# A change to a kernel

A Trainium2 kernel in raw Bass. Each change is traced through the code before it is run; then its result is given, and at the end why.

## The inputs

From the reference program:

~~~python
D_MODEL = 1024
BATCH = 1
SEQ = 256
DEPTH = 2
HEAD_DIM = 64
MIX_WIDTH = D_MODEL
GROUP_WIDTH = MIX_WIDTH // 2
N_HEADS = GROUP_WIDTH // HEAD_DIM
CONV_WIDTH = 31
MOBA_BLOCK = 256
MOBA_TOPK = 3
MOBA_Q_CHUNK = 32
NSA_KV_HEADS = 2
NSA_KV_WIDTH = NSA_KV_HEADS * HEAD_DIM
NSA_CMP_LEN = 32
NSA_CMP_STRIDE = 16
NSA_CMP_HIDDEN = 256
NSA_SEL_BLOCK = 64
NSA_TOPN = 16
NSA_WINDOW = 512
NSA_Q_CHUNK = 64
NSA_FORCE = 1e4
SWA_KV_HEADS = 2
SWA_KV_WIDTH = SWA_KV_HEADS * HEAD_DIM
SWA_WINDOW = 128
BAND_Q_BLOCK = 128
EPS = 1e-6
NEG = -1e30
TINY = 1e-30
EVEN_SIZES = (GROUP_WIDTH, GROUP_WIDTH, GROUP_WIDTH, GROUP_WIDTH, GROUP_WIDTH, GROUP_WIDTH, GROUP_WIDTH)
ODD_SIZES = (GROUP_WIDTH, NSA_KV_WIDTH, NSA_KV_WIDTH, NSA_KV_WIDTH, NSA_KV_WIDTH, NSA_KV_WIDTH,
             NSA_KV_WIDTH, 3 * N_HEADS, GROUP_WIDTH, GROUP_WIDTH, SWA_KV_WIDTH, SWA_KV_WIDTH, GROUP_WIDTH)
EVEN_IN = sum(EVEN_SIZES)
ODD_IN = sum(ODD_SIZES)
DEPTH_2 = 1
RET_HEADS = 4
RET_DK = 256
def setup_inputs(seed=0):
    out = dict(first_inputs(seed))
    for name, value in second_inputs(seed + 1).items():
        if name != "x":
            out[name + "_2"] = value
    return out
def setup_inputs(seed=0):
    import zlib
    import numpy as np
    out = dict(_drawn_inputs(seed))
    spreads = {}
    factors = {'norm_g': 4.363,
     'a_conv_b': 3.586,
     'a_ln_g': 8.0,
     'a_ln_b': 8.0,
     'b_qnorm_g': 8.0,
     'b_knorm_g': 8.0,
     'c_qnorm_g': 8.0,
     'c_knorm_cmp_g': 8.0,
     'c_knorm_slc_g': 8.0,
     'c_knorm_win_g': 8.0,
     'c_pos_k': 8.0,
     'c_pos_v': 35.793,
     'c_k_b1': 8.0,
     'c_k_b2': 37.169,
     'c_v_b1': 35.309,
     'c_v_b2': 22.521,
     'd_qnorm_g': 8.0,
     'd_knorm_g': 8.0,
     'd_sinks': 41.216,
     'norm1_g_2': 5.464,
     'ret_gn_g_2': 37.312,
     'ret_gn_b_2': 36.731,
     'norm2_g_2': 17.156,
     'norm_f_g_2': 24.008,
     'rel_bias_2': 27.355}
    for name, (base, spread) in spreads.items():
        noise = np.random.default_rng([zlib.crc32(name.encode()), seed]).standard_normal(out[name].shape)
        drawn = base * np.exp(spread * noise) if base else spread * noise
        out[name] = jnp.asarray(drawn.astype(out[name].dtype))
    for name, factor in factors.items():
        out[name] = (out[name] * factor).astype(out[name].dtype)
    return out
~~~

## The kernel

This version passes the check below. Parts that the changes do not touch are left out, as marked.

~~~python
import numpy as np
import concourse.bass as bass
from concourse import mybir
from contextlib import ExitStack
F32 = mybir.dt.float32
F32R = mybir.dt.float32r
ALU = mybir.AluOpType
ACT = mybir.ActivationFunctionType
AX = mybir.AxisListType
P = 128
S = 256
TT = S // P
D = 1024
KD = D // P
GW = 512
HD = 64
NH = 8
TAPS = 31
# ... lines 19 to 24 left out
UNIT = 2048
NRAW = 4
NHI = 3
NPP = 3
PADW = S + TAPS - 1
# ... lines 30 to 32 left out
HROW = 32
ARENA = 18568
EV = dict(uv=0, ug=512, za=1024, bq=1536, bk=2048, bv=2560, zb=3072)
OD = dict(qc=0, zc=1304, qd=1816, zd=2584)
OD_ONE = dict(kcvc=((512, 256),), kskw=((768, P), (1024, P)), vsvw=((896, P), (1152, P)), vdgt=((2456, P), (1280, 24)),
              kd=((2328, P),))
IN2 = dict(rq=0, rk=1024, rv=2048, rg=4096, ga=10752, gb=11776)
IN2_ATT = 6144
PAIRED = ("qc0", "qc1", "qd0", "qd1", "zc0", "zc1", "zd0", "zd1")
RET_FILL = [x for g in range(AG) for x in ([f"aq{g}_{i}" for i in range(2)], [f"ak{g}_{i}" for i in range(2)])] + \
# ... lines 43 to 50 stand in the diff
BRANCHES = ["wr0"] + [f"wa{i}" for i in range(4)] + [f"wr{i}" for i in range(1, 4)]
def fills_of(fill):
    return list(dict.fromkeys(x.split(".")[0] for items in fill for x in items if x != "/" and x[1] != ":"))
def late(items):
    return [x for x in items if x[:2] == "L:"]
def prompt(items):
    return [x[2:] for x in items if x[:2] == "E:"]
def around(items):
    at = items.index("/") if "/" in items else len(items)
    return items[:at], items[at + 1:]
def group_plan():
    own = lambda names: [(n, [n]) for n in names]
    parts_of = lambda n: [f"{n}a", f"{n}b"] if n[:2] == "ad" else [] if n == "modA" else [n]
    out = own(["uv0", "ug0", "uv1", "ug1"]) + [(f"dl{g}", []) for g in range(AG)]
# ... lines 65 to 73 left out
    rows = lambda n: [(n, [f"{n}a"]), (f"{n}:0", [f"{n}b"]), (f"{n}:1", [f"{n}b"])]
# ... lines 75 to 84 left out
PLAN = group_plan()
GROUPS = [g for g, _ in PLAN]
GROUP_AT = {n: i for i, n in enumerate(GROUPS)}
UNITS_OF = dict(PLAN)
WEIGHTS = list(dict.fromkeys(u for _, us in PLAN for u in us))
WEIGHT_AT = {n: i for i, n in enumerate(WEIGHTS)}
# ... lines 91 to 97 stand in the diff
        b = min(range(2 if g in TWO else NPP), key=lambda x: last.get(x, -1))
        bank[g], uses[g] = b, count.get(b, 0)
        last[b], count[b] = n, uses[g] + 1
    return bank, uses
BANK_OF, USES = take_banks()
def last_in(b, group):
    return [g for g in BANKED[:FILL_AT[group]] if BANK_OF[g] == b][-1]
SPLIT = [u for u in WEIGHTS[WEIGHT_AT["rq0"]:] if u[:2] != "ad"]
SPLIT_AT = {n: i for i, n in enumerate(SPLIT)}
# ... lines 107 to 112 left out
def take_slots(units, slots_of):
    at, before, last = [], [], {}
    for n, u in enumerate(units):
        at.append(min(slots_of(n, u), key=lambda x: last.get(x, -1)))
# ... lines 117 to 120 left out
EARLY = [NRAW + 2 + i for i in range(3)]
ALONE = {u: NRAW + 5 + i for i, u in enumerate(("ad9a", "ad9b", "ad10a", "ad10b", "ad11a", "ad11b"))}
def raw_slots_of(n, u):
    if u in ALONE:
        return [ALONE[u]]
    if u in SPLIT_AT:
        return range(NRAW + sum(n >= WEIGHT_AT[start] for start in RAW_MORE))
    return EARLY if n >= WEIGHT_AT["wo1_0"] else [*range(NRAW), *EARLY]
# ... lines 129 to 135 stand in the diff
            LOADS.remove(_u)
        LOADS.insert(LOADS.index(_before), _u)
def loads_after():
    out, most = {}, -1
    for u in LOADS:
        before = RAW_BEFORE[WEIGHT_AT[u]]
        if before is not None:
            most = max(most, LAST_READ[WEIGHTS[before]])
        elif u in ALONE:
            most = max(most, GROUP_AT["wr3" if u[2] == "1" else "wo1_0"])
        elif u in RAW_MORE:
# ... lines 147 to 150 left out
def raw_target(n):
    return 16 * RAW_AT[:n + 1].count(RAW_AT[n])
# ... lines 153 to 161 left out
ONES_AT = CONV_AT + 4 * TAPS
IDENT_AT = ONES_AT + P
SINKS_AT = IDENT_AT + P
EPS_AT = SINKS_AT + NH
N_COLS = EPS_AT + 1
# ... lines 167 to 202 left out
def mixer_kernel(nc, a, out):
    ctx = ExitStack()
    with ctx:
        sems = {}
        def sem(name):
            if name not in sems:
                sems[name] = ctx.enter_context(nc.semaphore(name))
            return sems[name]
        def sb(name, shape, dt=F32):
            return ctx.enter_context(nc.sbuf_tensor(name, shape, dt))
        def over(name, under, at, shape):
            return nc.alloc_sbuf_tensor_at(name, shape, F32R, offset=nc.lookup_mloc(under).addr + 4 * at)
        def cut(ap, n):
            return ap.rearrange("p (k n) -> p k n", n=n)
# ... lines 217 to 221 left out
        xT = sb("xT", [P, KD, S])
        parts = sb("parts", [P, 2, KD, S], F32R)
        h32 = nc.alloc_sbuf_tensor_at("h32", [P, KD, S], F32, offset=nc.lookup_mloc(parts).addr)
        wide = sb("wide", [P, KD * S])
        cols = sb("cols", [P, N_COLS])
# ... lines 227 to 237 left out
        rstd = sb("rstd", [P, 512])
        q_rstd = sb("q_rstd", [P, 3, 2, 8])
        stat = sb("stat", [P, 3, 20])
        bn = sb("bn", [P, 2, 10])
        tmp = sb("tmp", [P, 2, 512])
        arena = sb("arena", [P, ARENA])
        ones, ident, sinks, eps = (cols[:, at:at + n] for at, n in ((ONES_AT, P), (IDENT_AT, P), (SINKS_AT, NH), (EPS_AT, 1)))
        at = np.cumsum([0] + list(SMALL.values())).tolist()
        halves, kw2, vw2, vb2, rel = (small[:, at[i]:at[i + 1]] for i in range(len(SMALL)))
        kw2, vw2, vb2, rel = cut(kw2, 2 * HD), cut(vw2, HD), vb2[0:NCMP], rel[0:32]
        def place(at, *shape):
# ... lines 249 to 251 left out
            if len(shape) == 2:
                return cut(v, shape[1])
            if len(shape) == 3:
                return v.rearrange("p (a b c) -> p a b c", b=shape[1], c=shape[2])
            return v
        alibi = place(0, NH, S)
        swa = place(2048, NH, S)
        ada_cols = place(11904, 6 * D // HROW)
        silu_c = place(11520, KD, 32)
# ... lines 261 to 272 stand in the diff
        vs, vw, vd = place(L + 2816, 2, P), place(L + 3072, 2, P), place(L + 3328, 2, P)
        gates = place(L + 3584, 2, 24)
        kcn = place(L + 3632, 2 * NCMP)
        vcn = place(L + 3664, P)
        yT1 = place(L + 4232, KD, S)
        kcv = cut(wide[:, 0:512], S)
        pairs = wide[:, 512:1536].rearrange("p (v g t) -> p v g t", v=2, g=2)
        hid_row = cut(wide[:, 1536:2048], 2 * P)
# ... lines 281 to 299 left out
        raw_slots = [raw[:, i] for i in range(NRAW)] + [probT[:, 0:UNIT], arena[:, 16384:16384 + UNIT]] + \
# ... lines 301 to 321 left out
        st = ctx.enter_context(nc.psum_tensor("sums", [P, 512], F32))
        sc = [ctx.enter_context(nc.psum_tensor(f"scores{i}", [P, 512], F32)) for i in range(2)]
# ... lines 324 to 327 left out
        raw_in = [sem(f"raw_in{i}") for i in range(NRAW + 2 + len(EARLY) + len(ALONE))]
# ... lines 329 to 331 left out
        first_in, setup_in = sem("first_in"), sem("setup_in")
        x_in = [sem("x_in0"), sem("x_in1")]
        const_in, rot_in = sem("const_in"), sem("rot_in")
        h_full, h_hi, h_ready = sem("h_full"), sem("h_hi"), sem("h_ready")
        stream_sq = sem("stream_sq")
        norm_sq, norm_sum = sem("norm_sq"), sem("norm_sum")
        norm_var, norm_sqrt, norm_done = sem("norm_var"), sem("norm_sqrt"), sem("norm_done")
        sc_ready, sc_free = sem("sc_ready"), sem("sc_free")
        mx_ready, exp_done, p_ready = sem("mx_ready"), sem("exp_done"), sem("p_ready")
# ... lines 341 to 343 left out
        def col(name, k=0, n=1):
            return cols[:, COL_AT[name][0] + k:COL_AT[name][0] + k + n]
# ... lines 346 to 350 left out
        def evacuated(name):
            return bank_free[BANK_OF[name]], USES[name] + 1
        def free_of(name):
            return bank_free[BANK_OF[name]]
        def squares_of(name, k):
            return 4 * STREAM[name] + (k if name == "xf" else k // 2) + 1
        def norms_before(name):
            return sum(n not in STREAM for n in NORMS[:NORM_AT[name]])
        def rstd_of(name):
            if name in K_NORMS:
                return rstd[:, 320 + 8 * K_NORMS.index(name):][:, 0:8]
            if name in STREAM:
                return stream_rstd
# ... lines 364 to 368 left out
        class Steps:
            def __init__(self, eng, name):
                self.eng, self.sem, self.n = eng, sem(name), 0
            def did(self, ins):
                ins.then_inc(self.sem, 1)
                self.n += 1
            def settle(self):
                self.eng.wait_ge(self.sem, self.n)
# ... lines 377 to 385 stand in the diff
                    sp.wait_ge(proj_ready, LAST_READ[WEIGHTS[before]] + 1)
                elif u[:3] == "ad9":
                    sp.wait_ge(po_free, STEPS_TO["d"])
                elif u[:3] == "ad1":
                    sp.wait_ge(proj_ready, GROUP_AT["wr3"] + 1)
                elif u == RAW_MORE[0]:
                    sp.wait_ge(po_free, STEPS_TO["a"])
                elif u == RAW_MORE[1]:
                    sp.wait_ge(proj_ready, GROUP_AT["wr3"] + 1)
                size = int(np.prod(unit_shape(u)))
                sp.dma_start(raw_slots[RAW_AT[n]][:, 0:size], a["weights"][n][:, 0:size]).then_inc(raw_in[RAW_AT[n]], 16)
                if u == "bq1":
                    sp.dma_start(alibi, a["alibi"]).then_inc(sem("alibi_in"), 16)
                if u == "ug1":
                    for dst, src in ((onehot, a["onehot"]), (linemask, a["linemask"])):
                        sp.dma_start(dst, src).then_inc(sem("line_const_in"), 16)
                if u == "bq0":
                    sp.dma_start(fold, a["fold"]).then_inc(sem("fold_in"), 16)
                if u == "bv1":
                    for dst, src in ((cmp_bias[:], a["cmp_bias"]), (swa, a["swa"])):
                        sp.dma_start(dst, src).then_inc(const_in, 16)
                if u == "wo0_0":
                    for dst, src in ((cos_t[:], a["cos"]), (sin_t[:], a["sin"])):
                        sp.dma_start(dst, src).then_inc(rot_in, 16)
                if u == "rq3":
                    sp.wait_ge(po_free, STEPS_TO["d"])
                    sp.dma_start(decay, a["decay"]).then_inc(sem("decay_in"), 16)
                    sp.dma_start(late_fold, a["fold"]).then_inc(sem("late_fold_in"), 16)
                if u == "wo0_3":
                    sp.wait_ge(sem("line_ready"), 1)
                    sp.dma_start(line_d.rearrange("g h u -> h g u"), line).then_inc(sem("line_out"), 16)
                if u == "kskw":
                    sp.wait_ge(sem("line_out"), 16)
                    sp.dma_start(lines_d, line_d.rearrange("g h u -> (g h u)").unsqueeze(0).broadcast_to([P, AG * AH * LINE])) \
                        .then_inc(sem("lines_out"), 16)
                if u == "rv0a":
                    sp.wait_ge(sem("lines_out"), 16)
                    sp.wait_ge(sem("ada_cols"), ADA_GROUPS - 2)
                    row = AG * AH * LINE
                    skew = bass.AP(lines_d.tensor, P - 1, [[row - 1, P], [LINE, AG * AH], [1, S]])
                    sp.dma_start(dil_bias[:].rearrange("p g h j -> p (g h) j"), skew).then_inc(sem("dil_in"), 16)
# ... lines 427 to 442 left out
        def _(pe):
            state = dict(filled=0, norm=0, head=0, stream=0, lo=-1)
            def begin(name):
                assert state["filled"] <= FILL_AT[name] < state["filled"] + NPP, name
                if USES[name]:
                    pe.wait_ge(bank_free[BANK_OF[name]], USES[name])
                return bank(name)
            def end(last):
                last.then_inc(proj_ready, 1)
                state["filled"] += 1
# ... lines 453 to 480 left out
            def features(name, hi, lo, chunks, wait=None):
# ... lines 482 to 490 left out
                for i, (j, k, whi, wlo, u, in_unit) in enumerate(todo):
# ... lines 492 to 495 left out
                    dst = b[:, S * j:S * j + S]
# ... lines 497 to 503 left out
            def project(name, fresh=None):
                wait = None if fresh is None else lambda k: pe.wait_ge(h_ready, KD * fresh + k + 1)
                u = UNITS_OF[name][0]
                if u not in SPLIT_AT:
                    return plain(name, h32, wait)
                features(name, *h_parts, [[(u, P * j, 0)] for j in range(2)], wait)
# ... lines 510 to 575 left out
            def column_sums(k, first, stop):
                for t in range(TT):
                    at = S * k + P * t
                    last = nc.tensor.matmul(st[:, 2 * t:2 * t + 2], wide[:, at:at + P], ones[:, 0:2], start=first and t == 0,
                                            stop=stop and t == TT - 1)
                return last
            def stream_spread(name):
# ... lines 583 to 586 left out
                last.then_inc(sem("stream_spread"), 1)
# ... lines 588 to 616 left out
            def scores(u):
# ... lines 618 to 620 left out
                elif part == "c" and br == 0:
                    pe.wait_ge(norm_done, NORM_AT["cmp"] + 1)
                elif part != "a":
                    for group in key_groups("kd" if part == "d" else "kskw"):
                        pe.wait_ge(*evacuated(group))
# ... lines 626 to 658 left out
            def mix(u):
# ... lines 660 to 668 left out
                else:
                    for bi in range(2):
# ... lines 671 to 680 left out
                        for i, (v, p) in enumerate(todo):
# ... lines 682 to 685 left out
            def token_sums(chunks, done):
                for c in range(4):
                    last = nc.tensor.matmul(st[:, 0:S], ones[:], chunks[:, c, :], start=c == 0, stop=c == 3)
                last.then_inc(sem(done), 1)
            def between(name):
                if name == "N:kd":
                    spread("sp_kd", 0, 1, "kd")
                elif name[:2] == "ad":
                    ada(name)
# ... lines 695 to 700 stand in the diff
                elif name == "L:sq":
                    pe.wait_ge(sem("ln_sq"), 1)
                    token_sums(cut(wide[:, 1024:2048], S), "ln_sum")
                elif "." in name:
                    chunk(*name.split("."))
                elif name[1] != ":":
# ... lines 707 to 717 stand in the diff
                for u in units[begun:2]:
                    scores(u)
                for i, u in enumerate(units):
                    if i + 2 < len(units):
                        scores(units[i + 2])
                    before, after = around(fill[i])
# ... lines 724 to 746 left out
            def ada(name, silu=silu_c, middle=None):
                b = begin(name)
                for i, u in enumerate(UNITS_OF[name]):
# ... lines 750 to 752 left out
                    pe.wait_ge(raw_in[RAW_AT[n]], raw_target(n))
                    w = cut(raw_slots[RAW_AT[n]], 512)
                    for k in range(4):
                        last = nc.tensor.matmul(b[32 * k:32 * k + 32, :], silu[:, 4 * i + k, :], w[:, k, :],
                                                start=i == 0, stop=i == 1)
                end(last)
# ... lines 759 to 774 stand in the diff
            for g in range(AG):
                b = begin(f"dl{g}")
                end(nc.tensor.matmul(b[0:AH, 0:LINE], rel[:, AH * g:AH * g + AH], onehot[:, g, :], start=True, stop=True))
            project("bq0")
            project("bq1")
            head_sums("bq0")
            project("bk0")
            head_sums("bq1")
            project("bk1")
# ... lines 784 to 792 left out
            pe.wait_ge(*evacuated("bv1"))
            pe.wait_ge(*evacuated(last_in(2, "zb0")))
# ... lines 795 to 804 left out
            def y_of(layer):
                made = [(sem("y_a_ready"), 1), (sem("y_a_ready"), 2), (po_free, 2), (po_free, 4)] if layer == 0 else \
                    [(po_free, STEPS_TO["b"] + 2 * i + 2) for i in range(4)]
                return lambda k: pe.wait_ge(*made[k // 2]) if k % 2 == 0 else None
# ... lines 809 to 823 left out
            def hidden_rows(v, name, group):
                b = begin(group)
                for nb in range(2):
                    n = WEIGHT_AT[f"{name}{nb}"]
                    pe.wait_ge(raw_in[RAW_AT[n]], raw_target(n))
# ... lines 829 to 834 left out
            def hidden_columns(v, name, group):
                pe.wait_ge(*evacuated(group))
# ... lines 837 to 846 left out
            pe.wait_ge(*evacuated("hTk"))
# ... lines 848 to 857 left out
            pe.wait_ge(*evacuated("hTv"))
# ... lines 859 to 863 left out
            end(last)
            scores(PART["c"][0])
            chunk("zc0", "0")
            head_sums("kd")
            scores(PART["c"][1])
            chunk("zc0", "1")
            pe.wait_ge(*evacuated("vsvw"))
            pe.wait_ge(*evacuated("vdgt"))
            pe.wait_ge(*evacuated("vc2"))
# ... lines 873 to 881 stand in the diff
                    plain(f"wo1_{i}", yT1)
            output(1, "x2", product, ("ad8", "ad9"))
            project_two(("rq0", "rq1"), 2)
            pe.wait_ge(sem("ada_cols"), ADA_GROUPS - 2)
            mod_columns("modB", fold, ada_cols, ADA_ONE, ADA_TWO)
            for name in [f"rq{i}" for i in range(2, 4)] + [f"rk{i}" for i in range(4)]:
                project(name)
# ... lines 889 to 896 left out
            for h in range(RH):
                pe.wait_ge(*evacuated(f"rk{h}"))
# ... lines 899 to 908 left out
                pe.wait_ge(*evacuated(f"rv{h}:0"))
                pe.wait_ge(*evacuated(f"rv{h}:1"))
# ... lines 911 to 928 left out
            for n in "qk":
                for i in range(2):
                    pe.wait_ge(*evacuated(f"a{n}2_{i}"))
            scores(PART["a"][0])
            token_rows("av2", lambda: scores(PART["a"][1]))
            for t in range(TT):
                pe.wait_ge(*evacuated(f"av2:{t}"))
# ... lines 936 to 944 left out
            def merged_product(i):
                if i == 0:
                    ready = lambda k: pe.wait_ge(y_ready, 8 + k // 2 + 1)
# ... lines 948 to 969 left out
        def _(act):
# ... lines 971 to 988 left out
            def ready(name, ahead=True):
                if ahead:
                    passing(name)
                act.wait_ge(proj_ready, GROUP_AT[name] + 1)
                return bank(name)
            def copy_out(name, dst, fn=ACT.Copy, scale=1.0):
                b = ready(name)
                nc.scalar.activation(dst, b[:], fn, scale=scale).then_inc(free_of(name), 1)
# ... lines 997 to 1049 left out
            def transposed_out(u, rounds):
                part, step, br, last_br, at, qt, n = UNITS[u]
                m = 3 if part == "a" else 4
                for r in rounds:
# ... lines 1054 to 1060 left out
                    nc.scalar.activation(pT(u, br, r)[0:w, 0:m, :], cut(transposed(u, r)[0:w, 0:P * m], P), ACT.Copy).then_inc(pt_ready, 1)
            two = lambda t, i: fl(t[:, 2 * i:2 * i + 2])
            hi_of = lambda i: fl(parts[:, 0, 2 * i:2 * i + 2])
            def between(name):
                if name[0] == "z":
                    i = int(name[2])
                    dst = tmp[:, i] if name[1] == "a" else \
                        fl((yT0 if name[1] == "b" else yT1)[:, (0 if name[1] == "c" else 4) + 2 * i:][:, 0:2])
                    nc.scalar.activation(dst, ready(name)[:], ACT.Tanh, scale=0.5).then_inc(sem("z_tanh"), 1)
                elif name == "L:centre":
                    act.wait_ge(sem("ln_centred"), 1)
                    nc.scalar.activation(wide[:, 1024:2048], fl(yT0[:, 0:4]), ACT.Square).then_inc(sem("ln_sq"), 1)
                elif name == "L:var":
                    act.wait_ge(sem("ln_var"), 1)
                    nc.scalar.activation(rstd[:, 0:S], rstd[:, 0:S], ACT.Sqrt).then_inc(sem("ln_sqrt"), 1)
                elif name == "L:scale":
                    between("za1")
                    act.wait_ge(sem("ln_scaled"), 1)
                    for c in range(4):
                        nc.scalar.activation(wide[:, 1024 + S * c:1024 + S * c + S], yT0[:, c, :], ACT.Silu, bias=col("a_ln_b", c),
                                             scale=col("a_ln_g", c)).then_inc(sem("ln_silu"), 1)
# ... lines 1082 to 1108 left out
            def narrow_attention(units, fill):
                exps(units[0])
                for i, u in enumerate(units):
# ... lines 1112 to 1117 left out
                        exps(units[i + 1])
                    transposed_out(u, range(key_tiles(u)))
                    for name in late(fill[i]):
                        between(name)
            def operand_high(pieces):
                for i, (dst, src, wait) in enumerate(pieces):
# ... lines 1124 to 1130 stand in the diff
                stream_squares(2 * i, 2 * i + 2, (x_in[i // 2], 16))
            act.dma_start(small[:], a["small"]).then_inc(setup_in, 16)
            root("x0")
# ... lines 1134 to 1142 stand in the diff
            root("bq0")
            head_squares("bk0", fl(bkT[:, 0:2]))
            root("bq1")
            head_squares("bk1", fl(bkT[:, 2:4]))
            root("bk0")
            root("bk1")
# ... lines 1149 to 1151 left out
            narrow_attention(PART["b"], FILL_B)
# ... lines 1153 to 1160 left out
            act.wait_ge(*evacuated("kcvc"))
# ... lines 1162 to 1167 left out
            nc.scalar.activation(vs, values[:, :, 0:P], ACT.Copy).then_inc(sem("vs_ready"), 1)
            nc.scalar.activation(vw, values[:, :, P:2 * P], ACT.Copy).then_inc(free_of("vsvw"), 1)
# ... lines 1170 to 1174 left out
            nc.scalar.activation(vd, b[:, :, 0:P], ACT.Copy).then_inc(sem("vd_ready"), 1)
            root("qc1")
            nc.scalar.activation(gates, b[:, :, P:P + 24], ACT.Sigmoid).then_inc(free_of("vdgt"), 1)
            def hidden_silu(v, group, bias):
# ... lines 1179 to 1181 left out
                last.then_inc(free_of(group), 1)
            def hidden_copy(v, group):
                b = ready(group, v == 0)
                nc.scalar.activation(hid_row[:, v, :], b[:, 0:2 * P], ACT.Copy).then_inc(free_of(group), 1)
# ... lines 1186 to 1190 left out
            nc.scalar.activation(kcn, b[:, 0:30], ACT.Identity, bias=col("c_k_b2")).then_inc(free_of("kc2"), 1)
            act.wait_ge(*evacuated("kc2"))
            act.wait_ge(norm_sum, NORM_AT["cmp"])
# ... lines 1194 to 1223 left out
            for h in range(RH):
# ... lines 1225 to 1230 left out
                for half in range(2):
# ... lines 1232 to 1236 left out
                    last.then_inc(free_of(f"rt{h}_{half}"), 1)
# ... lines 1238 to 1250 left out
            def gained(k):
                nc.scalar.activation(h32[:, k, :], xT[:, k, :], ACT.Copy, scale=col("norm_f_g_2", k)).then_inc(sem("x_gained"), 1)
            for i in range(16):
# ... lines 1254 to 1256 left out
                act.wait_ge(*evacuated(f"f1_{i}"))
                nc.scalar.activation(two(hid_hi, i), tmp[:, i % 2], ACT.Square).then_inc(sem("hid_high"), 1)
# ... lines 1259 to 1265 left out
            for i in range(4):
                act.wait_ge(h_full, KD * 2 + i + 1)
                act.dma_start(out[:, 512 * i:512 * i + 512], wide[:, 512 * i:512 * i + 512]).then_inc(sem("stored"), 16)
            act.wait_ge(sem("stored"), 64)
        @block.vector
        def _(dve):
            own = Steps(dve, "dve_step")
            V = nc.vector
            def ready(name):
                dve.wait_ge(proj_ready, GROUP_AT[name] + 1)
                return bank(name)
            def variance(name):
                n = NORM_AT[name]
                w = NORM_W.get(name, 512)
                dve.wait_ge(norm_sum, n + 1)
                if name in K_NORMS:
                    V.tensor_scalar(rstd_of(name), st[:, 0:8], 1.0 / HD, EPS, ALU.mult, ALU.add).then_inc(norm_var, 1)
                    return
                if n:
                    dve.wait_ge(norm_done, n)
                if name in Q_NORMS:
                    V.tensor_scalar(rstd_of(name), st[:, 0:8], HD * EPS, None, ALU.add).then_inc(norm_var, 1)
                    return
                V.tensor_scalar(rstd[:, 0:w], st[:, 0:w], 1.0 / HD, EPS, ALU.mult, ALU.add).then_inc(norm_var, 1)
            def inverse(name, w):
                dve.wait_ge(norm_sqrt, NORM_AT[name] + 1)
                own.did(V.reciprocal(rstd[:, 0:w], rstd[:, 0:w]))
                own.settle()
            def stream_norm(name, gain, shift=None):
                n = STREAM[name]
                split = shift is not None
                def low(k):
                    dve.wait_ge(h_hi, KD * (n - 2) + k + 1)
                    h, hi = wide[:, S * k:S * k + S], parts[:, 0, k, :].bitcast(F32)
                    V.scalar_tensor_tensor(parts[:, 1, k, :], h, mod[:, shift + k:shift + k + 1], hi, ALU.add, ALU.subtract) \
                        .then_inc(h_ready, 1)
                dve.wait_ge(norm_sqrt, NORM_AT[name] + 1)
                V.reciprocal(stream_rstd, stream_rstd).then_inc(norm_var, 1)
                dve.wait_ge(sem("stream_spread"), n + 1)
                spread = st[:, S:2 * S]
                if name == "xf":
                    for i in range(4):
                        dve.wait_ge(sem("x_gained"), 2 * i + 2)
                        V.tensor_tensor(cut(wide[:, 512 * i:512 * i + 512], S), h32[:, 2 * i:2 * i + 2],
# ... lines 1310 to 1316 stand in the diff
                        low(k)
                V.tensor_copy(bn[:, 0, 9:10], stream_rstd[:, 0:1]).then_inc(norm_done, 1)
            def head_norm_end(name, src, dst, gain):
                if name in COLUMNS:
                    dve.wait_ge(norm_sqrt, NORM_AT[name] + 1)
                    if name in Q_NORMS:
                        dve.wait_ge(*evacuated(src))
                    V.reciprocal(rstd_of(name), rstd_of(name)).then_inc(norm_done, 1)
# ... lines 1325 to 1327 left out
                dve.wait_ge(*evacuated(src))
                V.scalar_tensor_tensor(dst, dst, col(gain), rstd[:, 0:w], ALU.mult, ALU.mult).then_inc(norm_done, 1)
            def keys_out(group, src, dst, gain):
                dve.wait_ge(*evacuated(src))
                b = ready(group)
                V.scalar_tensor_tensor(dst, b[:, 0:dst.shape[-1]], col(gain), dst, ALU.mult, ALU.mult).then_inc(free_of(group), 1)
            def score_max(u):
# ... lines 1335 to 1339 left out
                if part != "a":
                    dve.wait_ge(norm_done, NORM_AT[f"{'bq' if part == 'b' else 'q' + part}{at}"] + 1)
                if part == "a":
                    for g in range(AG):
                        ins = V.tensor_tensor_reduce(out=e[:, g, 0:n], in0=sc[g // 2][:, S * (g % 2):S * (g % 2) + n],
                                                     in1=dil_bias[:, g, at, S - n:S], scale=1.0, scalar=-3e38,
                                                     op0=ALU.add, op1=ALU.max, accum_out=s[:, g:g + 1])
                    ins.then_inc(sc_free, 1)
                    dve.wait_ge(sc_free, u + 1)
                    V.tensor_reduce(s[:, 4:5], s[:, 0:3], AX.X, ALU.max, negate=True).then_inc(mx_ready, 1)
                    return
                for i in range(4):
# ... lines 1352 to 1355 left out
                    ins = V.scalar_tensor_tensor(e[:, i, 0:n], sc[f][:, S * bi:S * bi + n],
                                                 q_rstd[:, "bcd".index(part), at, i8:i8 + 1], bias, ALU.mult, ALU.add)
                    if i < 3:
                        own.did(ins)
                    else:
                        ins.then_inc(sc_free, 1)
                own.settle()
                dve.wait_ge(sc_free, u + 1)
# ... lines 1364 to 1381 stand in the diff
                m = 1 if part == "a" else 4
                dve.wait_ge(exp_done, u + 1)
                if part == "d":
                    own.did(V.tensor_tensor(s[:, 8:12], s[:, 8:12], s[:, 12:16], ALU.add))
                    own.settle()
                if part == "c" and br == 0:
                    own.did(V.tensor_scalar(s[:, 8:8 + m], s[:, 8:8 + m], 1e-30, None, ALU.max))
                    own.settle()
                own.did(V.reciprocal(s[:, 8:8 + m], s[:, 8:8 + m]))
                own.settle()
                if part == "a":
                    V.tensor_scalar(e[:, 0:AG, 0:n], e[:, 0:AG, 0:n], s[:, 8:9], None, ALU.mult).then_inc(p_ready, 1)
# ... lines 1394 to 1400 left out
            def mixed_out(u):
# ... lines 1402 to 1411 left out
                dve.wait_ge(*evacuated(gate))
                y = y[:, c + 2 * at:c + 2 * at + 2, P * qt:P * qt + P]
                V.scalar_tensor_tensor(y, cut(po[:, 0:S], P), 0.5, y, ALU.mult, ALU.mult).then_inc(po_free, 1)
            def gate_out(name):
# ... lines 1416 to 1421 left out
                V.scalar_tensor_tensor(t, t, 1.0, bank(name)[:], ALU.add, ALU.mult).then_inc(free_of(name), 1)
            def ada_out(name, flip=ada_flip, table=ada_cols, first=0):
                g = int(name[2:]) - first
                V.transpose(flip, ready(name)[:]).then_inc(free_of(name), 1)
                dve.wait_ge(*evacuated(name))
                V.tensor_copy(table[:, 16 * g:16 * g + 16], cut(flip, HROW)[:, :, 0]).then_inc(sem("ada_cols"), 1)
                state["cols"] = state.get("cols", 0) + 1
                dve.wait_ge(sem("ada_cols"), state["cols"])
            def mod_out(name, lo, hi):
                b = cut(ready(name)[:, 0:4 * (hi - lo)], 4)
                for c in range(4):
                    rows = slice(HROW * c, HROW * c + HROW)
                    ins = V.tensor_tensor(mod[rows, lo:hi], b[rows, :, c], col("b_ada_2", lo, hi - lo)[rows], ALU.add)
                    if c < 3:
                        own.did(ins)
                ins.then_inc(free_of(name), 1)
                own.settle()
                dve.wait_ge(*evacuated(name))
            def between(name):
# ... lines 1441 to 1449 left out
                elif name == "L:centre":
# ... lines 1451 to 1453 left out
                    V.tensor_tensor(y_a, y_a, every(rstd[:, 0:S]), ALU.subtract).then_inc(sem("ln_centred"), 1)
                elif name == "L:var":
                    dve.wait_ge(sem("ln_sum"), 1)
                    dve.wait_ge(sem("ln_centred"), 1)
                    V.tensor_scalar(rstd[:, 0:S], st[:, 0:S], 1.0 / GW, EPS, ALU.mult, ALU.add).then_inc(sem("ln_var"), 1)
                elif name == "L:scale":
# ... lines 1460 to 1462 left out
                    V.tensor_tensor(y_a, y_a, every(rstd[:, 0:S]), ALU.mult).then_inc(sem("ln_scaled"), 1)
                elif name[:2] == "rg":
                    i = int(name[2])
                    y = fl(yretT[:, 2 * i:2 * i + 2])
                    dve.wait_ge(*evacuated(f"rt{i // 2}_{i % 2}"))
                    dve.wait_ge(*evacuated(name))
                    V.tensor_tensor(y, y, tmp[:, i % 2], ALU.mult).then_inc(sem("rg_done"), 1)
# ... lines 1470 to 1505 left out
            def operand_low(pieces):
                for dst, src, hi in pieces:
                    state["y"] += 1
                    dve.wait_ge(y_hi, state["y"])
                    V.tensor_tensor(dst, src, hi.bitcast(F32), ALU.subtract).then_inc(y_ready, 1)
# ... lines 1511 to 1525 stand in the diff
            def taps(i, lo, hi):
                for tap in range(lo, hi):
                    for c in (2 * i, 2 * i + 1):
                        y, h = yT0[:, c, :], hpad[:, c, tap:tap + S]
                        if tap == 0:
                            own.did(V.tensor_scalar(y, h, conv_col(c, 0), col("a_conv_b", c), ALU.mult, ALU.add))
                        else:
                            dve.wait_ge(own.sem, own.n - 1)
                            own.did(V.scalar_tensor_tensor(y, h, conv_col(c, tap), y, ALU.mult, ALU.add))
# ... lines 1535 to 1537 left out
            for g in range(AG):
                b = ready(f"dl{g}")
                V.tensor_tensor(line[:, g, :], b[0:AH, 0:LINE], linemask[:, g, :], ALU.add).then_inc(free_of(f"dl{g}"), 1)
            for g in range(AG):
                dve.wait_ge(*evacuated(f"dl{g}"))
            V.tensor_copy(bn[0:AH, 1, 9:10], line[:, 0, 0:1]).then_inc(sem("line_ready"), 1)
# ... lines 1544 to 1564 left out
            V.tensor_copy(bn[:, 1, 9:10], yT0[:, 0, 0:1]).then_inc(sem("conv_done"), 1)
            score_max(PART["b"][1])
            def conv_end():
                for c in range(2):
# ... lines 1569 to 1571 left out
                    dve.wait_ge(*evacuated(f"za{c}"))
# ... lines 1573 to 1576 left out
            def fold_squares(name, i):
                if i < 3:
                    dve.wait_ge(stream_sq, squares_of(name, 2 * i + 1))
                    a, b = (wide[:, S * k:S * k + S] for k in (2 * i, 2 * i + 1))
                    V.tensor_tensor(a, a, b, ALU.add).then_inc(sem("sq_folded"), 1)
            def residual(layer):
                for i in range(4):
                    b = ready(f"wo{layer}_{i}")
                    x = fl(xT[:, 2 * i:2 * i + 2])
                    V.tensor_tensor(x, b[:], x, ALU.add).then_inc(free_of(f"wo{layer}_{i}"), 1)
# ... lines 1587 to 1597 left out
            for v, pos in enumerate(("c_pos_k", "c_pos_v")):
                for g in range(2):
                    src = pairs[:, v, g, :]
# ... lines 1601 to 1668 left out
            for name in BRANCHES:
# ... lines 1670 to 1673 left out
                gate, dst = (gaT, mT) if name[1] == "r" else (gbT, gbT)
# ... lines 1675 to 1681 left out
            def gated_residual(names, per, gate):
                for i, name in enumerate(names):
                    b = ready(name)
                    for j in range(per):
                        k = per * i + j
                        ins = V.scalar_tensor_tensor(xT[:, k, :], b[:, S * j:S * j + S], mod[:, gate + k:gate + k + 1], xT[:, k, :],
# ... lines 1688 to 1738 left out
def lay_out(inputs):
    v = {n: np.asarray(inputs[n]) for n in inputs}
    tiles = lambda w: w.reshape(-1, P, w.shape[-1]).transpose(1, 0, 2).reshape(P, -1)
    def unit(u):
# ... lines 1743 to 1770 left out
        if u[:2] == "wo":
            src, c = (v["w_out"][0] if u[2] == "0" else v["w_o_2"][0]), 0
        elif u[:2] == "f1":
            src, c, i = v["w_ff1_2"][0], 0, int(u[3:])
        elif u[:2] in EV:
            src, c = v["e_w_in"][0], EV[u[:2]]
        elif u[:2] in IN2:
            src, c = v["w_in_2"][0], IN2[u[:2]]
        else:
            src, c = v["w_in_2"][0], IN2_ATT + 1536 * int(u[2]) + 512 * "qkv".index(u[1])
        return tiles(src[:, c + 256 * i:c + 256 * i + 256])
    weights = np.zeros((len(WEIGHTS), P, UNIT), np.float32)
    for n, u in enumerate(WEIGHTS):
        part = unit(u)
# ... lines 1785 to 1793 left out
    small = [(p[:, None] // HD == p[None, :] // HD).astype(np.float32), kw2, tiles(v["c_v_w2"][0]),
             np.broadcast_to(np.tile(v["c_v_b2"].reshape(HD), 2), (P, 2 * HD)), rel]
# ... lines 1796 to 1809 left out
~~~

## The check

Each version is built for the chip and then run in the instruction-level simulator with its race detector on. The run must end, and the outputs must be finite and agree with the reference within bounds. A version can fail by a data race, a semaphore race, a deadlock, NaN or inf, wrong values, a read of memory that it has not written, or a refusal by the build. The simulator fills memory that was never written with NaN and refuses most reads of bytes that still belong to an earlier tile.

## Change 1, to the kernel above

~~~diff
--- before.py
+++ after.py
@@ -43,8 +43,8 @@
     [[f"av{g}"] for g in range(AG)]
 FILL_B = [x.split() for x in ("zb1 ad0 L:mean E:zb0", "za0 L:sq E:zb1 E:ad0 L:centre", "za1 E:za0 L:var", "ad1 L:scale")]
 FILL_CD = [x.split() for x in (
-    "N:kd E:zc0", "zc1.0 E:kd", "zc1.1", "ad4 E:zc1", "zd0.0 E:ad4", "zd0.1", "ad5 E:zd0", "zd1.0 E:ad5", "zd1.1", "ad6 E:zd1",
-    "E:ad6", "modA", "ad7 E:modA", "E:ad7", "", "")]
+    "N:kd E:zc0", "zc1.0 E:kd", "zc1.1", "modA E:zc1", "ad4 E:modA", "zd0.0 E:ad4", "", "zd0.1", "ad5 E:zd0", "E:ad5", "zd1.0",
+    "zd1.1", "ad6 E:zd1", "ad7 H:wo1_0 E:ad6", "H:wo1_1 E:ad7", "")]
 HEAD_B, HEAD_CD = ["bv1", "sp_bk1", "zb0"], ["vc2", "zc0", "sp_kd"]
 GATED = [f"rg{i}" for i in range(8)] + [f"ga{i}" for i in range(4)] + [f"gb{i}" for i in range(4)]
 FILL_A = [[GATED[2 * i], "/", GATED[2 * i + 1]] for i in range(8)]
@@ -91,7 +91,7 @@
 LAST_READ = {u: max(i for i, (_, us) in enumerate(PLAN) if u in us) for u in WEIGHTS}
 BANKED = [g for g in GROUPS if f"{g}:1" not in GROUP_AT]
 FILL_AT = {n: i for i, n in enumerate(BANKED)}
-TWO = {"zb0", "zc0", "sp_kd", *fills_of(FILL_B), *fills_of(FILL_CD)}
+TWO = {"zb0", "zc0", "sp_kd", "wo1_0", "wo1_1", *fills_of(FILL_B), *fills_of(FILL_CD)}
 def take_banks():
     bank, uses, last, count = {}, {}, {}, {}
     for n, g in enumerate(BANKED):
@@ -129,7 +129,7 @@
 RAW_AT, RAW_BEFORE = take_slots(WEIGHTS, raw_slots_of)
 HI_AT, HI_BEFORE = take_slots(SPLIT, lambda n, u: range(NHI + sum(n >= SPLIT_AT[start] for start in HI_MORE)))
 LOADS = [u for u in WEIGHTS if u not in ("ad8a", "ad8b", "ad9a", "ad9b", "ad10a", "ad10b", "ad11a", "ad11b")]
-for _us, _before in ((("rq0", "rq1"), "wo1_0"), (("rq2",), "wo1_3"), (("ad8a", "ad8b", "ad9a", "ad9b"), "rq3"),
+for _us, _before in ((("rq0", "rq1"), "wo1_2"), (("rq2",), "wo1_3"), (("ad8a", "ad8b", "ad9a", "ad9b"), "rq3"),
                      (("ad10a", "ad10b", "ad11a", "ad11b"), "f1_2")):
     for _u in _us:
         if _u in LOADS:
@@ -261,12 +261,13 @@
         fold = place(11776, P)
         late_fold, late_cols, late_flip = sq[:, 0:P], rstd[:, S:S + HROW], wide[:, 0:512]
         late_silu = cut(sq[:, P:P + S], HROW)
-        stream_rstd = rstd[:, 352:356]
+        stream_rstd, no_sinks = rstd[:, 352:356], rstd[:, 360:368]
         line = arena[0:AH, 10240:10240 + AG * LINE].rearrange("p (g u) -> p g u", g=AG)
         L = 12288
         bqT, bkT, bv = place(L, 4, S), place(L + 1024, 4, S), place(L + 2048, 2, GW)
         hpad = place(L + 3072, 4, PADW)
         yT0 = place(L + 4232, KD, S)
+        x_scaled = yT0
         u_val = cut(wide[:, 0:1024], S)
         qcT, qdT = place(L, 4, S), place(L + 1024, 4, S)
         ksT, kwT, kdT = place(L + 2048, S), place(L + 2304, S), place(L + 2560, S)
@@ -377,9 +378,11 @@
         block = ctx.enter_context(nc.Block())
         @block.sync
         def _(sp):
-            for i in range(2):
+            for i, half_in in enumerate((sem("uv0_half"), raw_in[RAW_AT[0]])):
+                at = slice(UNIT // 2 * i, UNIT // 2 * (i + 1))
                 sp.dma_start(xT[:, 4 * i:4 * i + 4], cut(a["x"], S)[:, 4 * i:4 * i + 4]).then_inc(x_in[i], 16)
-            for u in LOADS:
+                sp.dma_start(raw_slots[RAW_AT[0]][:, at], a["weights"][0][:, at]).then_inc(half_in, 16)
+            for u in LOADS[1:]:
                 n = WEIGHT_AT[u]
                 before = RAW_BEFORE[n]
                 if before is not None:
@@ -695,6 +698,8 @@
                 elif name == "modA":
                     pe.wait_ge(sem("ada_cols"), ADA_ONE // 4)
                     mod_columns(name, fold, ada_cols, 0, ADA_ONE)
+                elif name[:2] == "H:":
+                    output_half(name[2:], 0, yT1, y_of(1))
                 elif name == "L:mean":
                     pe.wait_ge(sem("conv_done"), 1)
                     token_sums(yT0[:, 0:4], "ln_mean")
@@ -707,11 +712,11 @@
                     project(name)
             def output_half(name, half, y, piece):
                 plain(name, y, piece, range(KD // 2 * half, KD // 2 * (half + 1)), fresh=half == 0, done=half == 1)
-            def chunk(name, j):
+            def chunk(name, j, src=h32):
                 b, c = begin(name) if j == "0" else bank(name), P * int(j)
                 w = whole(name)
                 for k in range(KD):
-                    last = nc.tensor.matmul(b[:, 2 * c:2 * c + S], w[:, k, c:c + P], h32[:, k, :], start=k == 0, stop=k == KD - 1)
+                    last = nc.tensor.matmul(b[:, 2 * c:2 * c + S], w[:, k, c:c + P], src[:, k, :], start=k == 0, stop=k == KD - 1)
                 if c + P == unit_shape(name)[1]:
                     end(last)
             def attention(units, fill, begun=0):
@@ -759,16 +764,28 @@
             def mod_columns(name, folding, table, lo, hi):
                 b = begin(name)
                 end(nc.tensor.matmul(b[:, 0:4 * (hi - lo)], folding, table[:, 4 * lo:4 * hi], start=True, stop=True))
+            def first_unit(name):
+                b = begin(name)
+                w = cut(raw_slots[RAW_AT[0]], 256)
+                pe.wait_ge(sem("uv0_half"), 16)
+                for k in range(KD):
+                    pe.wait_ge(sem("x_scaled"), k + 1)
+                    if k == KD // 2:
+                        pe.wait_ge(raw_in[RAW_AT[0]], raw_target(0))
+                    for j in range(2):
+                        last = nc.tensor.matmul(b[:, S * j:S * j + S], w[:, k, P * j:P * j + P], x_scaled[:, k, :],
+                                                start=(k, j) == (0, 0), stop=(k, j) == (KD - 1, 1))
+                end(last)
+            first_unit("uv0")
             pe.wait_ge(first_in, 16)
-            for k in range(KD):
-                pe.wait_ge(stream_sq, squares_of("x0", k))
-                last = column_sums(k, k == 0, k == KD - 1)
-            last.then_inc(norm_sum, 1)
+            pe.wait_ge(sem("x0_folded"), 1)
+            column_sums(0, True, True).then_inc(norm_sum, 1)
             state["norm"] += 1
+            chunk("ug0", "0", x_scaled)
             stream_spread("x0")
-            project("uv0", fresh=0)
-            for name in ("ug0", "uv1", "ug1"):
-                project(name)
+            chunk("ug0", "1", x_scaled)
+            project("uv1", fresh=0)
+            project("ug1")
             pe.wait_ge(setup_in, 16)
             pe.wait_ge(sem("line_const_in"), 32)
             pe.wait_ge(sem("silu_c_ready"), 1)
@@ -873,9 +890,6 @@
             pe.wait_ge(*evacuated(last_in(2, "zc0")))
             narrow_attention(PART["c"] + PART["d"], FILL_CD)
             def product(i):
-                if i == 0:
-                    for j in range(2):
-                        output_half(f"wo1_{j}", 0, yT1, y_of(1))
                 if i < 2:
                     output_half(f"wo1_{i}", 1, yT1, y_of(1))
                 else:
@@ -1124,7 +1138,8 @@
                     for w in wait:
                         act.wait_ge(*w)
                     nc.scalar.activation(dst, src, ACT.Copy).then_inc(y_hi, 1)
-            act.dma_start(cols[:], a["vectors"]).then_inc(first_in, 16)
+            act.dma_start(cols[:, 0:16], a["vectors"][:, 0:16]).then_inc(sem("norm_g_in"), 16)
+            act.dma_start(cols[:, 16:], a["vectors"][:, 16:]).then_inc(first_in, 16)
             act.wait_ge(first_in, 16)
             table(ACT.Sqrt)
             for i in range(4):
@@ -1134,9 +1149,10 @@
             act.wait_ge(sem("silu_c_zero"), 1)
             nc.scalar.activation(silu_c[:, :, 0], col("c_2", 0, 8), ACT.Silu).then_inc(sem("silu_c_ready"), 1)
             table(ACT.Sigmoid)
-            for i in range(2):
-                copy_out(f"uv{i}", wide[:, 512 * i:512 * i + 512])
-                copy_out(f"ug{i}", tmp[:, i], fn=ACT.Sigmoid)
+            act.wait_ge(*evacuated("ug0"))
+            nc.scalar.activation(tmp[:, 0], tmp[:, 0], ACT.Sigmoid).then_inc(sem("ug0_gate"), 1)
+            copy_out("uv1", wide[:, 512:1024])
+            copy_out("ug1", tmp[:, 1], fn=ACT.Sigmoid)
             table(ACT.Sqrt)
             head_squares("bq0", fl(bqT[:, 0:2]))
             head_squares("bq1", fl(bqT[:, 2:4]))
@@ -1310,7 +1326,7 @@
                                         spread.unsqueeze(1).broadcast_to([P, 2, S]), ALU.mult).then_inc(h_full, 1)
                     return
                 for k in range(KD):
-                    dst, made = (h32[:, k, :], h_ready) if n < 2 else (wide[:, S * k:S * k + S], h_full)
+                    dst, made = (h32[:, k, :], h_ready) if n == 1 else (wide[:, S * k:S * k + S], h_full)
                     V.scalar_tensor_tensor(dst, xT[:, k, :], gain[:, k:k + 1], spread, ALU.mult, ALU.mult).then_inc(made, 1)
                 if split:
                     for k in range(KD):
@@ -1364,18 +1380,15 @@
                 if part == "b" or part == "c" and br:
                     V.tensor_reduce(s[:, 4:8], e[:, :, 0:n], AX.X, ALU.max, negate=True).then_inc(mx_ready, 1)
                     return
-                own.did(V.tensor_reduce(s[:, 0:4], e[:, :, 0:n], AX.X, ALU.max))
+                own.did(V.tensor_reduce(s[:, 0:4], e[:, :, 0:n], AX.X, ALU.max, negate=True))
                 own.settle()
-                sk = sinks[:].rearrange("p (f b) -> p f b", f=2)[:, :, 2 * at:2 * at + 2]
-                if part == "d":
-                    own.did(V.tensor_tensor(cut(s[:, 0:4], 2), cut(s[:, 0:4], 2), sk, ALU.max))
-                    own.settle()
-                ins = V.tensor_scalar(s[:, 4:8], s[:, 0:4], -1e28, -1.0, ALU.max, ALU.mult)
-                if part == "d":
-                    own.did(ins)
-                    own.settle()
-                    ins = V.tensor_tensor(cut(s[:, 12:16], 2), cut(s[:, 4:8], 2), sk, ALU.add)
-                ins.then_inc(mx_ready, 1)
+                if part == "c":
+                    V.tensor_scalar(s[:, 4:8], s[:, 0:4], 1e28, None, ALU.min).then_inc(mx_ready, 1)
+                    return
+                sk, down = (cut(v[:], 4)[:, :, 2 * at:2 * at + 2] for v in (sinks, no_sinks))
+                own.did(V.tensor_tensor(cut(s[:, 4:8], 2), cut(s[:, 0:4], 2), down, ALU.min))
+                own.settle()
+                V.tensor_tensor(cut(s[:, 12:16], 2), cut(s[:, 4:8], 2), sk, ALU.add).then_inc(mx_ready, 1)
             def normalise(u):
                 part, step, br, last_br, at, qt, n = UNITS[u]
                 e, s = prob(u), stat[:, u % 3]
@@ -1511,15 +1524,33 @@
             def parts_low(src, pieces=range(4)):
                 operand_low([(two(parts[:, 1], i), two(src, i), two(parts[:, 0], i)) for i in pieces])
             V.memset(silu_c[:], 0.0).then_inc(sem("silu_c_zero"), 1)
+            own.did(V.memset(hpad[:, :, 0:TAPS - 1], 0.0))
+            dve.wait_ge(sem("norm_g_in"), 16)
+            for k in range(KD):
+                dve.wait_ge(x_in[k // 4], 16)
+                V.tensor_scalar(x_scaled[:, k, :], xT[:, k, :], col("norm_g", k), None, ALU.mult).then_inc(sem("x_scaled"), 1)
             dve.wait_ge(first_in, 16)
-            for i in range(2):
-                dve.wait_ge(x_in[i], 16)
-            stream_norm("x0", col("norm_g", 0, 8))
-            own.did(V.memset(hpad[:, :, 0:TAPS - 1], 0.0))
+            own.did(V.tensor_scalar(no_sinks, sinks, -1.0, None, ALU.mult))
+            dve.wait_ge(stream_sq, 4)
+            for n in (1024, 512):
+                own.did(V.tensor_tensor(wide[:, 0:n], wide[:, 0:n], wide[:, n:2 * n], ALU.add))
+                own.settle()
+            V.tensor_tensor(wide[:, 0:S], wide[:, 0:S], wide[:, S:2 * S], ALU.add).then_inc(sem("x0_folded"), 1)
+            dve.wait_ge(norm_sqrt, 1)
+            V.reciprocal(stream_rstd, stream_rstd).then_inc(norm_var, 1)
+            dve.wait_ge(sem("stream_spread"), 1)
+            dve.wait_ge(sem("x_scaled"), KD)
+            own.did(V.tensor_copy(rstd[:, 0:S], st[:, S:2 * S]))
             own.settle()
+            for k in range(KD):
+                V.tensor_tensor(h32[:, k, :], x_scaled[:, k, :], rstd[:, 0:S], ALU.mult).then_inc(h_ready, 1)
+            V.tensor_copy(bn[:, 0, 9:10], stream_rstd[:, 0:1]).then_inc(norm_done, 1)
+            rows = rstd[:, 0:S].unsqueeze(1).broadcast_to([P, 2, S])
+            for name, dst in (("uv0", u_val[:, 0:2]), ("ug0", cut(tmp[:, 0], S))):
+                V.tensor_tensor(dst, cut(ready(name)[:], S), rows, ALU.mult).then_inc(free_of(name), 1)
             def padded(i):
                 dve.wait_ge(*evacuated(f"uv{i}"))
-                dve.wait_ge(*evacuated(f"ug{i}"))
+                dve.wait_ge(*((sem("ug0_gate"), 1) if i == 0 else evacuated("ug1")))
                 V.tensor_tensor(hpad[:, 2 * i:2 * i + 2, TAPS - 1:], cut(tmp[:, i], S), u_val[:, 2 * i:2 * i + 2], ALU.mult) \
                     .then_inc(sem("hpad_ready"), 1)
                 dve.wait_ge(sem("hpad_ready"), i + 1)
~~~

### Trace

**Step 1. Hunks in order.**
- `FILL_CD`: `modA` moves before `ad4`, `zd0`/`zd1` chunks shift, and `H:wo1_0`, `H:wo1_1` are new.
- `TWO` gains `wo1_0`, `wo1_1` (PSUM banks 0 and 1 only).
- `LOADS`: `rq0`, `rq1` go before `wo1_2`.
- New views: `no_sinks = rstd[:, 360:368]`, `x_scaled = yT0`.
- SP: `xT` and weight 0 alternate in halves; new semaphore `uv0_half`.
- PE: `H:` branch, `chunk(..., src)`, `first_unit`, one folded column sum, and `product` loses its first halves.
- ACT: `cols` in two DMAs (`norm_g_in`, `first_in`); `uv0`/`ug0` copies become one in-place sigmoid with `ug0_gate`.
- DVE: `n == 1` test, `score_max` rewritten, start rewritten.

**Step 2. Weight 0.** `at` is 0:1024, then 1024:2048. `w = cut(raw, 256)` has 8 chunks; k=0..3 lie in the first half, guarded by `uv0_half` 16. At k=4 PE waits `raw_in[RAW_AT[0]]` for `raw_target(0)` = 16. Each DMA here has its own semaphore. `LOADS[1:]` drops exactly `uv0`, the first weight. The next load of that slot waits on `proj_ready`, raised after the last matmul. Nothing is loaded twice.

**Step 3. `cols` in two DMAs.** Could a reader of columns 0:16 hold only `first_in`? The Trainium skill's DMA page gives no order between DMAs of one queue. DVE waits `norm_g_in` before everything except two memsets. ACT's squares read `xT`. `root("x0")` follows PE's sum, which follows `x0_folded`, issued by DVE after its `norm_g_in` wait; the later `silu_c` and `a_ln_g` reads come behind that. PE reads `ones`, above 16, after `first_in`. `COL_AT` is left out, so whether `norm_g` sits inside 0:16 is not printed; the name `norm_g_in` only suggests it.

**Step 4. `x_scaled` memory.** It is arena 12288+4232 = 16520 to 18568. `hpad` is 15360 to 15360+4*286 = 16504, disjoint. The arena slot at 16384 overlaps `yT0`, but it has index NRAW+1, which `raw_slots_of` gives only to late `SPLIT` units. EARLY slot and `onehot` placements are left out. EARLY slots also serve while conv taps write `yT0`, so overlap there would already clash; `onehot` cannot be checked.

**Step 5. Fold.** ACT raises `stream_sq` to 4 for x0 (`k // 2 + 1`). DVE adds 1024, settles, adds 512, settles, and adds the last 256 into `wide[:, 0:256]` with `x0_folded`. `column_sums(0, True, True)` writes st columns 0:2 with start, then 2:4 without. The bank's bits were cleared by the first, so the second overwrites. In-place `tensor_tensor` has exact overlap and no two-port mode.

**Step 6. PE order and deadlock.** uv0 (bank 0, filled 0→1), sum, ug0 chunk 0 (bank 1), spread, chunk 1, uv1 (bank 2), ug1 (bank 0, waits one free). Chunk 1 starts in the same bank: bits are cleared, but finished data in columns 0:256 stays. DVE raises `x_scaled` to 8 before waiting for `stream_sq`, `norm_sqrt` and `stream_spread`, so uv0 can finish. h32 comes next, eight `h_ready`, and uv1 waits k+1. Then DVE empties uv0 and ug0, both already ended on PE, and ug1 gets bank 0. No cycle.

**Step 7. rstd copy and evacuation.** `rstd[:, 0:S]` gets `st[:, S:2S]`, then `own.settle()`. The h32 products also wait `x_scaled` 8. Later variance writes are on DVE behind the reads, with the `hpad_ready` wait between. In `V.tensor_tensor(dst, cut(ready(name)[:], S), rows, ...)` only one input is PSUM, and shapes are [P,2,256]. Tokens are on the free axis, so scaling after the product equals scaling before it. `u_val[:, 0:2]` is wide 0:512; PE read wide 0:256 before `stream_spread`. ACT's uv1 copy to 512:1024 is behind `h_ready` and therefore behind the fold.

**Step 8. Gate.** ACT waits `evacuated("ug0")`, bank_free[1] ≥ 1, from the DVE write of `tmp[:, 0]`; sigmoid in place raises `ug0_gate`. `padded(0)` waits uv0's free and `ug0_gate`, so both inputs are complete. The second increment of bank_free[0] needs PE past the first.

**Step 9. `score_max`.** Negated reduce gives -max. For c, min(-max, 1e28) equals -(max(max, -1e28)). For d, min(-max, -sink) = -max(max, sink); the lost clamp is covered by a finite sink. `s[:, 12:16]` adds sink after settle. `cut(sinks, 4)` is the former (f=2, b=4) view. Each read after write is settled.

**Step 10. Does `no_sinks` survive until d?** It is written once at the start. K norms sit at 320+8i, reaching 360 only with a sixth. `variance` writes `rstd[:, 0:w]` with w default 512 for names outside Q and K lists. `cmp` is such a name; its data are 30 wide, but `NORM_W` is left out. L: steps use 0:256. The retained lines show no write over 360:368; this stays an open exposure.

**Step 11. `FILL_CD` and banks.** Old and new both have 16 entries. Banks: zc0 1, sp_kd 0, zc1 1, modA 0 (after E:kd), ad4 1 (E:zc1, item 3), zd0 0 (E:modA, item 4), ad5 1 (E:ad4, item 5), zd1 0 (E:zd0, item 8), ad6 1 (E:ad5, item 9), ad7 0 (E:zd1, item 12), wo1_0 1 (E:ad6, item 13), wo1_1 0 (E:ad7, item 14). The last two rely on a release in the same item. The loop bodies are left out, but `FILL_B` item 0 has that shape: ad0 takes zb0's bank with `E:zb0`. That pattern gives the order a body already honours.

**Step 12. `modA` early.** PE waits `ada_cols >= ADA_ONE // 4` with ad0..ad3 done, if the groups before ad4 are all evacuated. Twelve groups of 4 mod columns give 48. A shift and scale pair is 16 columns, four groups, which fits. If `ADA_ONE` were 24, PE would wait for 6 before issuing ad4 and hang. The constant is left out; x2's norm needs only 16.

**Step 13. Early halves of wo1.** `y_of(1)` for k=0..3 waits po_free at b+2 and b+4, the end of c, whose 12 units end at index 11. Item 13 comes after. `plain` opens wo1_0 without ending it; wo1_1 then has FILL_AT = filled+1, inside the assert of 3. No other group begins between. wo1_2 in bank 2 starts after half 1 waits for all d output, so mix readers are gone. Gate zd1 is emptied at item 12; units after that need it.

**Step 14. Loads.** wo1_0 and wo1_1 now precede rq0 and rq1. The order of weights in `PLAN` is unchanged, since modA carries none.

**Step 15. Weighing.** No printed line yields a certain fault. Open exposures are `no_sinks` in `rstd` (wrong values), `ADA_ONE` (hang) and hidden placements against `x_scaled` (race). The riskiest new access is `x_scaled` as operand and its reuse by the taps; it is closed by `ready("ug0")` and `padded` before any tap. The forecast is a pass.

Verdict before the run: it passes the check (chance of passing: 77 in 100).

### Result

The version passed the check. It also gave the right result on a Trainium2 chip.

## Why change 1 passed

A near version failed with a data race:

~~~text
PsumBankConflict: PSUM bank conflict (core 0): DVE READ(sums) and the earlier Activation READ(sums) both use PSUM bank 3, partitions 0-31, and nothing orders them: the earlier instruction is Activation instruction #11 and engine DVE is only synchronized with Activation instructions through #9.
Prior Instruction I-7335 : ACT Activation wait:S[stream_spread]>=1 out=[dt.float32@rstd_set:[[512, 128], [1, 256]]] in=[dt.float32@sums_set+256:[[512, 128], [1, 256]], 0, 1, 0] func=ActivationFunctionType.Copy  update:S[x0_rows]++1
[cut]
~~~

From that version to this one:

~~~diff
--- before.py
+++ after.py
@@ -44,6 +44,6 @@
 FILL_B = [x.split() for x in ("zb1 ad0 L:mean E:zb0", "za0 L:sq E:zb1 E:ad0 L:centre", "za1 E:za0 L:var", "ad1 L:scale")]
 FILL_CD = [x.split() for x in (
-    "N:kd E:zc0", "zc1.0 E:kd", "zc1.1", "E:zc1", "ad4", "zd0.0 E:ad4", "modA", "zd0.1 E:modA", "zd1.0 E:zd0", "ad5", "zd1.1 E:ad5",
-    "ad6 E:zd1", "ad7 E:ad6", "H:wo1_0 E:ad7", "H:wo1_1", "")]
+    "N:kd E:zc0", "zc1.0 E:kd", "zc1.1", "modA E:zc1", "ad4 E:modA", "zd0.0 E:ad4", "", "zd0.1", "ad5 E:zd0", "E:ad5", "zd1.0",
+    "zd1.1", "ad6 E:zd1", "ad7 H:wo1_0 E:ad6", "H:wo1_1 E:ad7", "")]
 HEAD_B, HEAD_CD = ["bv1", "sp_bk1", "zb0"], ["vc2", "zc0", "sp_kd"]
 GATED = [f"rg{i}" for i in range(8)] + [f"ga{i}" for i in range(4)] + [f"gb{i}" for i in range(4)]
@@ -1149,6 +1149,4 @@
             act.wait_ge(sem("silu_c_zero"), 1)
             nc.scalar.activation(silu_c[:, :, 0], col("c_2", 0, 8), ACT.Silu).then_inc(sem("silu_c_ready"), 1)
-            act.wait_ge(sem("stream_spread"), 1)
-            nc.scalar.activation(rstd[:, 0:S], st[:, S:2 * S], ACT.Copy).then_inc(sem("x0_rows"), 1)
             table(ACT.Sigmoid)
             act.wait_ge(*evacuated("ug0"))
@@ -1543,8 +1541,9 @@
             dve.wait_ge(sem("stream_spread"), 1)
             dve.wait_ge(sem("x_scaled"), KD)
+            own.did(V.tensor_copy(rstd[:, 0:S], st[:, S:2 * S]))
+            own.settle()
             for k in range(KD):
-                V.tensor_tensor(h32[:, k, :], x_scaled[:, k, :], st[:, S:2 * S], ALU.mult).then_inc(h_ready, 1)
+                V.tensor_tensor(h32[:, k, :], x_scaled[:, k, :], rstd[:, 0:S], ALU.mult).then_inc(h_ready, 1)
             V.tensor_copy(bn[:, 0, 9:10], stream_rstd[:, 0:1]).then_inc(norm_done, 1)
-            dve.wait_ge(sem("x0_rows"), 1)
             rows = rstd[:, 0:S].unsqueeze(1).broadcast_to([P, 2, S])
             for name, dst in (("uv0", u_val[:, 0:2]), ("ug0", cut(tmp[:, 0], S))):
~~~

The easiest place to break was the x0 row scale in `st[:, S:2 * S]`. Two engines may not touch one PSUM bank and quadrant unordered, even when both only read. The message enforces this, and the Trainium skill's PSUM page agrees: it lists ScalarE read with VectorE read as a collision.

In the near version, ACT waited for `stream_spread` and copied `st[:, S:2 * S]` into `rstd[:, 0:S]`. DVE waited for the same semaphore and used `st[:, S:2 * S]` in the h32 products. The DVE wait on `x0_rows` stood only after those products, so DVE was synchronized with ACT only through #9 while the ACT read was #11. The message prints the ACT instruction but not the DVE one; a h32 product is the likely partner.

Here ACT's read is gone. The two versions also differ in `FILL_CD`, which orders work of the later c and d attention and touches neither of these reads. DVE alone issues `own.did(V.tensor_copy(rstd[:, 0:S], st[:, S:2 * S]))`. Then `own.settle()` orders the copy before the h32 products and the later products through `rows`, all of which read SBUF `rstd`. PE reaches `project("uv1", fresh=0)` only behind `h_ready`, so its later writes to the sums bank follow the copy.

The trace in hindsight. The forecast was right. Step 7 decided it: it traced the copy, the settle and the later readers, but did not ask whether ACT reads the same bank, so the main risk was only partly closed. Step 15 ranked `x_scaled` as riskiest instead.

Step 3 rested on the unseen `COL_AT`, step 4 on hidden placements, step 10 on `NORM_W`, steps 11 and 13 on left-out loop bodies and step 12 on the unseen `ADA_ONE`. The pass settles, for the simulated run, that no hang, race or wrong value came from them. The separate chip result was also right.

To carry over. When a row in PSUM gets a second consumer on another engine, check that the two reads of that bank are ordered by a wait, since read against read also collides; one copy to SBUF by a single engine, settled before use, avoids it here.
